# A change to a kernel

A Trainium2 kernel in raw Bass. Each change is traced through the code before it is run; then its result is given, and at the end why.

## The inputs

From the reference program:

~~~python
D_MODEL = 1024
BATCH = 1
SEQ = 256
DEPTH = 2
GRID_W = 64
HEAD_DIM = 64
EPS = 1e-6
ROPE_THETA = 10000.0
Q_BLOCK = 128
NEG_INF = -1e30
NA_HEADS = 4
NA_WIN_ROWS = 8
NA_WIN_COLS = 16
GQA_Q_HEADS = 6
GQA_KV_HEADS = 2
DIL_GROUPS = ((128, 1), (512, 4), (2048, 16))
DIL_HEADS_PER_GROUP = 2
DIL_HEADS = len(DIL_GROUPS) * DIL_HEADS_PER_GROUP
QA_W = NA_HEADS * HEAD_DIM
QB_W = GQA_Q_HEADS * HEAD_DIM
QC_W = DIL_HEADS * HEAD_DIM
KA_W = NA_HEADS * HEAD_DIM
KB_W = GQA_KV_HEADS * HEAD_DIM
KC_W = DIL_HEADS * HEAD_DIM
Q_W = QA_W + QB_W + QC_W
KV_W = KA_W + KB_W + KC_W
N_BRANCHES = 3
GATE_W = N_BRANCHES * D_MODEL
IN_W = Q_W + 2 * KV_W + GATE_W
BR_A = NA_HEADS * HEAD_DIM
BR_B = GQA_Q_HEADS * HEAD_DIM
BR_C = DIL_HEADS_PER_GROUP * HEAD_DIM
BRANCH_W = BR_A + BR_B + BR_C
FFN_DIM = 2816
N_EXPERTS = 8
TOP_K = 2
EXPERT_DIM = 3584
kernel_name = 'hybrid_gated_mixer_encoder'
_drawn_inputs = setup_inputs
def setup_inputs(seed: int = 0) -> dict:
    key = jax.random.key(seed)
    ks = jax.random.split(key, 12)
    n_dense = (DEPTH + 1) // 2
    n_moe = DEPTH // 2
    f32 = jnp.float32
    nrm = jax.random.normal
    x = nrm(ks[0], (BATCH, SEQ, D_MODEL), f32)
    norm_gains = 1.0 + 0.1 * nrm(ks[1], (DEPTH, 2, D_MODEL), f32)
    w_in = nrm(ks[2], (DEPTH, D_MODEL, IN_W), f32) * D_MODEL ** -0.5
    qk_gains = 1.0 + 0.1 * nrm(ks[3], (DEPTH, 3, 2, HEAD_DIM), f32)
    na_rpb = 0.1 * nrm(ks[4], (DEPTH, NA_HEADS, 2 * NA_WIN_ROWS - 1, 2 * NA_WIN_COLS - 1), f32)
    branch_scale = jnp.concatenate([
        jnp.full((BR_A,), BR_A ** -0.5, f32),
        jnp.full((BR_B,), BR_B ** -0.5, f32),
        jnp.full((BR_C,), BR_C ** -0.5, f32)])
    w_branch = nrm(ks[5], (DEPTH, BRANCH_W, D_MODEL), f32) * branch_scale[None, :, None]
    w_out = nrm(ks[6], (DEPTH, D_MODEL, D_MODEL), f32) * D_MODEL ** -0.5
    ffn_w_gu = nrm(ks[7], (n_dense, D_MODEL, 2 * FFN_DIM), f32) * D_MODEL ** -0.5
    ffn_w_down = nrm(ks[8], (n_dense, FFN_DIM, D_MODEL), f32) * FFN_DIM ** -0.5
    moe_router = nrm(ks[9], (n_moe, D_MODEL, N_EXPERTS), f32) * D_MODEL ** -0.5
    moe_w_gu = nrm(ks[10], (n_moe, N_EXPERTS, D_MODEL, 2 * EXPERT_DIM), f32) * D_MODEL ** -0.5
    moe_w_down = nrm(ks[11], (n_moe, N_EXPERTS, EXPERT_DIM, D_MODEL), f32) * EXPERT_DIM ** -0.5
    return {'x': x, 'norm_gains': norm_gains, 'w_in': w_in, 'qk_gains': qk_gains,
            'na_rpb': na_rpb, 'w_branch': w_branch, 'w_out': w_out,
            'ffn_w_gu': ffn_w_gu, 'ffn_w_down': ffn_w_down, 'moe_router': moe_router,
            'moe_w_gu': moe_w_gu, 'moe_w_down': moe_w_down}
def setup_inputs(seed=0):
    import zlib
    import numpy as np
    out = dict(_drawn_inputs(seed))
    spreads = {}
    factors = {}
    for name, (base, spread) in spreads.items():
        noise = np.random.default_rng([zlib.crc32(name.encode()), seed]).standard_normal(out[name].shape)
        drawn = base * np.exp(spread * noise) if base else spread * noise
        out[name] = __import__('jax').numpy.asarray(drawn.astype(out[name].dtype))
    for name, factor in factors.items():
        out[name] = (out[name] * factor).astype(out[name].dtype)
    return out
~~~

## The kernel

This version passes the check below. Parts that the changes do not touch are left out, as marked.

~~~python
from contextlib import ExitStack
import numpy as np
import concourse.bass as bass
from concourse import mybir
F32 = mybir.dt.float32
F32R = mybir.dt.float32r
I32 = mybir.dt.int32
ALU = mybir.AluOpType
ACT = mybir.ActivationFunctionType
AX_X = mybir.AxisListType.X
P = 128
SEQ, D_MODEL, DEPTH = 256, 1024, 2
BLOCKS = SEQ // P
DC = D_MODEL // P
HEAD = 64
GRID_W = 64
GRID_ROWS = SEQ // GRID_W
EPS = 1e-6
SCALE = HEAD ** -0.5
NEG = -1e30
NA_HEADS, NA_WIN_ROWS, NA_WIN_COLS = 4, 8, 16
RPB_ROWS, RPB_COLS = 2 * NA_WIN_ROWS - 1, 2 * NA_WIN_COLS - 1
GQA_Q, GQA_KV = 6, 2
GQA_REP = GQA_Q // GQA_KV
DIL_GROUPS = ((128, 1), (512, 4), (2048, 16))
DIL_PER_GROUP = 2
DIL_HEADS = len(DIL_GROUPS) * DIL_PER_GROUP
Q_HEADS = NA_HEADS + GQA_Q + DIL_HEADS
K_HEADS = NA_HEADS + GQA_KV + DIL_HEADS
QK_HEADS = Q_HEADS + K_HEADS
Q_W, KV_W = Q_HEADS * HEAD, K_HEADS * HEAD
QK_W = Q_W + KV_W
QKV_W = Q_W + 2 * KV_W
GATE_W = 3 * D_MODEL
BRANCH_W = (NA_HEADS + GQA_Q + DIL_PER_GROUP) * HEAD
OC = BRANCH_W // P
FFN = 2816
EXPERTS, EXPERT_DIM = 8, 3584
SLOTS = 128
ROUNDS = -(-SEQ // SLOTS)
TILE = 2048
COLS = 512
QKV_TILES = 2 * QKV_W // COLS
GATE_TILES = GATE_W // 256
BRANCH_TILES = D_MODEL // 256
OUT_TILES = DC // 2
FFN_COLS = 256
FFN_STEPS = FFN // FFN_COLS
FBLOCKS = EXPERT_DIM // COLS
JB = COLS // P
MOE_TILES = 6 * FBLOCKS
DENSE_RING = 6
MOE_RING = 14
HI_RING = 3
SCATTER_BANKS = (2, 3, 6, 7)
C_IDENT = 0
C_TRI = C_IDENT + P
C_ONES = C_TRI + P
C_IOTA = C_ONES + P
C_IOTA8 = C_IOTA + SLOTS
C_BAND = C_IOTA8 + EXPERTS
C_MOD4 = C_BAND + BLOCKS * SEQ
C_MOD16 = C_MOD4 + 4
C_COLM = C_MOD16 + 16
C_ROPE = C_COLM + GRID_W
C_END = C_ROPE + 2 * 2 * BLOCKS * HEAD
# ... lines 67 to 82 left out
UNITS = softmax_units()
NU = len(UNITS)
SCORE_TILES = [(u, g) for u, unit in enumerate(UNITS) for g in range(len(unit[0]))]
NS = len(SCORE_TILES)
MASKED_TILES = [i for i, (u, g) in enumerate(SCORE_TILES) if UNITS[u][3] != "B"]
QKT_PAIRS = QK_HEADS // 4
QKT_BANKS = (6, 7, 2, 3)
GATE_PAIRS = GATE_W // (2 * P)
EARLY_PAIRS = 2
GATE_CHUNKS = [3, 3, 2, 2, 2] + [1] * (NU + 1 - 5)
GATE_AT = [range(2 * EARLY_PAIRS + sum(GATE_CHUNKS[:u]), 2 * EARLY_PAIRS + sum(GATE_CHUNKS[:u + 1])) for u in range(NU + 1)]
# ... lines 94 to 110 left out
def moe_tiles():
    tiles = []
    for f in range(FBLOCKS):
        tiles += [("g", f, 0), ("g", f, 1), ("u", f, 0), ("u", f, 1)]
        if f:
            tiles += [("d", f - 1, 0), ("d", f - 1, 1)]
    return tiles + [("d", FBLOCKS - 1, 0), ("d", FBLOCKS - 1, 1)]
DENSE = dense_tiles()
MOE = moe_tiles()
ND = len(DENSE)
PLACE = {t: n for n, t in enumerate(DENSE)}
WIDTH = [OC * 256 if kind == "branch" else TILE for kind, _, _ in DENSE] + [TILE] * len(MOE)
MOE_PLACE = {t: j for j, t in enumerate(MOE)}
def build(nc, x_in, norm_gains, w_in, qk_gains, na_rpb, w_branch, w_out, ffn_w_gu, ffn_w_down,
# ... lines 125 to 135 left out
    with ExitStack() as ctx:
        def sb(name, cols, dt=F32, scope=ctx):
            return scope.enter_context(nc.sbuf_tensor(name, [P, cols], dt))
        def sb_split(name, cols):
            with ExitStack() as scope:
                raw = sb(name, cols, F32, scope)
            return raw, sb(name + "_lo", cols, F32R)
        def sem(name):
            return ctx.enter_context(nc.semaphore(name))
        bank = [ctx.enter_context(nc.psum_tensor(f"bank{i}", [P, 512], F32)) for i in range(8)]
# ... lines 146 to 190 left out
        def pair(hi, lo, n, inner):
            return [v[:, 0:n].rearrange("p (c t) -> p c t", t=inner) for v in (hi, lo)]
# ... lines 193 to 215 left out
        rsum = exp_rsum[:, :].rearrange("p (u b) -> p u b", b=BLOCKS)
        ident = cst[:, C_IDENT:C_IDENT + P]
        tri = cst[:, C_TRI:C_TRI + P]
        ones = cst[:, C_ONES:C_ONES + P]
# ... lines 220 to 228 left out
        def cut(n):
            at[0] += n
            return moe_area[:, at[0] - n:at[0]]
# ... lines 232 to 237 left out
        def route_tile(i):
            return route[:, i * BLOCKS * EXPERTS:(i + 1) * BLOCKS * EXPERTS].rearrange("p (b e) -> p b e", b=BLOCKS)
        lg, eq, cand, is_first, lg2, is_second, sel, gate, rank, gate_t, rank_t = [route_tile(i) for i in range(11)]
        rank_x, gate_x = [v.rearrange("p b e -> p (b e)").rearrange("p (e b) -> p e b", b=BLOCKS) for v in (rank_t, gate_t)]
        def pick_tile(i):
            return pick[:, i * BLOCKS:(i + 1) * BLOCKS]
# ... lines 244 to 251 left out
        gainT_done, gainT_ready = sem("gainT_done"), sem("gainT_ready")
# ... lines 253 to 285 left out
        OVER = ROUNDS > 1
        def used(layer, kind, i):
            return PLACE[(kind, layer, i)] + 1
        def moe_used(item, j):
            return item * MOE_TILES + (ND + j + 1)
        def ffn_bank(s, g):
            return bank[g] if s == 0 else bank[4 + 2 * (s % 2) + g]
        def o_place(u):
            col = UNITS[u][2]
            return slice(col % P, col % P + HEAD), col // P
        def moe_slot(j):
            return slot_order[j % MOE_RING]
        def split_hi(act, n, landed, raw, free):
            act.wait_ge(*landed)
            if free is not None:
                act.wait_ge(w_used, free)
            nc.scalar.copy(hi_slot[n % HI_RING][:, 0:WIDTH[n]], raw[:, 0:WIDTH[n]]).then_inc(hi_ready, 1)
        def split_lo(eng, n, slot, hi_count, begun=False):
            eng.wait_ge(hi_ready, hi_count)
            cols = slice(WIDTH[n] // 2 if begun else 0, WIDTH[n])
            raw, hi, lo = [v[:, cols] for v in (raw_slot[slot], hi_slot[n % HI_RING], lo_slot[slot])]
            eng.tensor_tensor(lo, raw, hi, ALU.subtract).then_inc(lo_ready, 1)
        class Splitter:
            def __init__(self, eng, part):
                self.eng, self.part, self.next, self.next_moe, self.begun = eng, part, 0, 0, False
            def dense(self, upto):
                for n in range(self.next, min(upto, ND)):
                    slot = n % DENSE_RING
                    if self.part == "hi":
                        split_hi(self.eng, n, (slot_landed[slot], 16 * (n // DENSE_RING + 1)), raw_slot[slot],
                                 n - HI_RING + 1 if n >= HI_RING else None)
                    else:
                        split_lo(self.eng, n, slot, n + 1, self.begun)
                    self.next, self.begun = n + 1, False
            def dense_half(self, upto):
                self.dense(upto - 1)
                n = self.next
                if n < upto and not self.begun:
                    self.eng.wait_ge(hi_ready, n + 1)
                    cols = slice(0, WIDTH[n] // 2)
                    self.eng.tensor_tensor(lo_slot[n % DENSE_RING][:, cols], raw_slot[n % DENSE_RING][:, cols],
                                           hi_slot[n % HI_RING][:, cols], ALU.subtract)
                    self.begun = True
            def moe(self, item, upto):
                for j in range(self.next_moe, min(upto, MOE_TILES)):
# ... lines 331 to 340 left out
        def passes(eng, first_picks, body, next_round=None):
            def one_round(first_item):
                first_picks(first_item)
                with eng.Fori(0, EXPERTS - 1) as e:
                    body(first_item + e, e, True)
                body(first_item + (EXPERTS - 1), EXPERTS - 1, False)
            one_round(0)
# ... lines 348 to 358 left out
                def rows(w):
                    return w.rearrange("(c p) n -> p c n", p=P)
# ... lines 361 to 404 left out
            def load_first(before, e):
                for j in range(MOE_RING):
                    sp.wait_ge(w_used, moe_used(before, MOE_TILES - MOE_RING + j))
                    load_tile(j, e)
            def load_rest(item, e):
                for j in range(MOE_RING, MOE_TILES):
                    sp.wait_ge(w_used, moe_used(item, j - MOE_RING))
                    load_tile(j, e)
            def load_round(first_item):
                with sp.Fori(0, EXPERTS - 1) as e:
                    load_rest(first_item + e, e)
                    load_first(first_item + e, e + 1)
                load_rest(first_item + (EXPERTS - 1), EXPERTS - 1)
# ... lines 418 to 438 left out
        def _(pool):
            steps = [0]
            def own(ins):
                steps[0] += 1
                ins.then_inc(pool_step, 1)
                pool.wait_ge(pool_step, steps[0])
            own(nc.gpsimd.memset(neg_half[:, :], -0.5))
            def load_bias(layer):
                table = na_rpb[layer, 0:1, 0, 0:1]
                for b in range(BLOCKS):
                    for half in range(P // GRID_W):
                        r = b * (P // GRID_W) + half
                        for head in range(NA_HEADS):
                            offset = (layer * NA_HEADS + head) * RPB_ROWS * RPB_COLS \
                                + (NA_WIN_ROWS - GRID_ROWS + r) * RPB_COLS + NA_WIN_COLS - GRID_W
                            src = bass.AP(table.tensor, offset,
                                          [[1, GRID_W], [RPB_COLS, GRID_ROWS], [1, GRID_W]])
                            dst = bias[half * GRID_W:(half + 1) * GRID_W, b, head, :]
                            pool.dma_start(dst.rearrange("p (r c) -> p r c", c=GRID_W), src)\
                                .then_inc(bias_loaded, 16)
            def norm_power(k):
                for b in range(BLOCKS):
                    first, second = [sumsq[:, 2 * b + half:2 * b + half + 1] for half in range(2)]
                    pool.wait_ge(sumsq_done, 2 * BLOCKS * k + 2 * b + 2)
                    own(nc.gpsimd.tensor_scalar(first, first, second, EPS, ALU.add, ALU.add))
                    nc.gpsimd.tensor_tensor(rstd[:, b:b + 1], first, neg_half[:, 0:1], ALU.pow).then_inc(rstd_ready, 1)
            def head_power(layer, lo, hi, pieces):
                pool.wait_ge(ss_done, 8 * layer + pieces)
                v = ss[:, :, lo:hi]
                own(nc.gpsimd.tensor_scalar(v, v, 1.0 / HEAD, EPS, ALU.mult, ALU.add))
                half = neg_half[:, 0:BLOCKS * (hi - lo)].rearrange("p (b h) -> p b h", b=BLOCKS)
                nc.gpsimd.tensor_tensor(hr[:, :, lo:hi], v, half, ALU.pow).then_inc(head_rstd_ready, 1)
# ... lines 471 to 493 left out
            def bias_mask(layer):
                pool.wait_ge(bias_loaded, 16 * BLOCKS * 2 * NA_HEADS * (layer + 1))
                v = bias_sb[:, :].rearrange("p (n c) -> p n c", c=GRID_W)
                nc.gpsimd.tensor_tensor(v, v, colmask.unsqueeze(1).broadcast_to([P, v.shape[1], GRID_W]),
                                        ALU.add).then_inc(bias_ready, 1)
# ... lines 499 to 519 left out
            def norm_squares(k):
                for b in range(BLOCKS):
                    if k == 0:
                        act.wait_ge(x_loaded[b], 16)
                    for half in range(2):
                        if k:
                            act.wait_ge(x_ready, 4 * (k - 1) + 2 * b + half + 1)
                            act.wait_ge(rstd_ready, BLOCKS * k)
                        cols = slice(half * 512, (half + 1) * 512)
                        nc.scalar.activation(h[:, b, cols], x[:, b, cols], ACT.Square, scale=D_MODEL ** -0.5,
                                             accum_out=sumsq[:, 2 * b + half:2 * b + half + 1]).then_inc(sumsq_done, 1)
            def hT_hi(k):
                for c in range(DC):
                    if c < 4:
                        act.wait_ge(xT_done, 4 * k + c + 1)
                    else:
                        act.wait_ge(hT_ready, DC * k + c - 3)
                    if k == 0 and c == 0:
                        act.wait_ge(gainT_ready, 1)
                    nc.scalar.activation(hT[k % 2][0][:, c, :], bank[4 + c % 4][:, c // 4 * SEQ:(c // 4 + 1) * SEQ],
                                         ACT.Copy, scale=gains[:, k, c:c + 1]).then_inc(hT_hi_ready, 1)
# ... lines 541 to 564 left out
            def gate_out(layer, p):
                last_tile = used(layer, "gate", p)
                split.dense(last_tile + 1)
                act.wait_ge(w_used, last_tile)
                nc.scalar.copy(gatesT[:, 2 * p:2 * p + 2, :].rearrange("p i t -> p (i t)"),
                               bank[4 + p % 2][:, :]).then_inc(gate_copied, 1)
# ... lines 571 to 584 left out
            def probT_out(layer, u):
                for g in range(len(UNITS[u][0])):
                    s = SCORE_TILES.index((u, g))
                    act.wait_ge(probT_done, NS * layer + s + 1)
                    if g == 0 and NU * layer + u:
                        act.wait_ge(pv_done, NU * layer + u)
                    nc.scalar.copy(probT[:, 2 * g:2 * g + 2, :].rearrange("p c t -> p (c t)"),
                                   bank[6 + s % 2][:, :]).then_inc(probT_ready, 1)
            def oT_hi_part(layer, u):
                rows, chunk = o_place(u)
                act.wait_ge(pv_done, NU * layer + u + 1)
                nc.scalar.copy(oT[0][rows, chunk, :], bank[3][rows, 0:SEQ]).then_inc(oT_hi_ready, 1)
            def sigmoid(layer, m):
                v = gatesT[:, m:3 * DC:DC, :]
                nc.scalar.activation(v, v, ACT.Sigmoid).then_inc(sigmoid_done, 1)
            def merged_hi_part(layer, m):
                act.wait_ge(merged_sum, DC * layer + m + 1)
                nc.scalar.copy(mergedT[0][:, m, :], gate_sum[m % 2]).then_inc(merged_hi_ready, 1)
# ... lines 603 to 662 left out
            def picked_hi_part(item):
                for g in range(2):
                    act.wait_ge(picked_done, item * 2 + (g + 1))
                    nc.scalar.copy(pickedT[0][:, 4 * g:4 * g + 4, :].rearrange("p c t -> p (c t)"),
                                   bank[4 + g][:, :]).then_inc(picked_hi, 1)
            def first_picks(item):
                split.moe(item, 3)
                picked_hi_part(item)
            def expert(item, e, more):
                def act_hi_part(f):
                    act.wait_ge(actT_done, item * FBLOCKS + f + 1)
                    if f >= 2:
                        act.wait_ge(w_used, moe_used(item, MOE_PLACE[("d", f - 2, 1)]))
                    nc.scalar.copy(actT[0][:, f % 2].rearrange("p j t -> p (j t)"), bank[6][:, :]).then_inc(act_hi, 1)
# ... lines 677 to 700 left out
        def _(dve):
            steps = [0]
            def own(ins):
                steps[0] += 1
                ins.then_inc(dve_step, 1)
                dve.wait_ge(dve_step, steps[0])
# ... lines 707 to 724 left out
            def head_sums(layer, i):
                n, b = i // 2, i % 2
                heads = min(8, QK_HEADS - 8 * n)
                dve.wait_ge(square_done, 8 * layer + i + 1)
                nc.vector.tensor_reduce(ss[:, b, 8 * n:8 * n + heads],
                                        square[i % 2][:, 0:heads * HEAD].rearrange("p (h d) -> p h d", d=HEAD),
                                        AX_X, ALU.add).then_inc(ss_done, 1)
# ... lines 732 to 769 left out
            def masked_scores(layer, u):
                tiles, _, _, kind = UNITS[u]
                n = len(tiles) * SEQ
                if kind != "B":
# ... lines 774 to 796 left out
                    nc.vector.tensor_reduce(nmax[:, u, :], score_area[:, 0:BLOCKS * n].rearrange("p (b k) -> p b k", b=BLOCKS),
                                            AX_X, ALU.max, negate=True).then_inc(max_ready, 1)
                else:
                    s = SCORE_TILES.index((u, 0))
                    dve.wait_ge(score_done, NS * layer + s + 1)
                    own(nc.vector.tensor_reduce(nmax[:, u, :], bank[s % 3][:, :].rearrange("p (b k) -> p b k", b=BLOCKS),
                                                AX_X, ALU.max, negate=True))
                    nc.vector.tensor_scalar(nmax[:, u, :], nmax[:, u, :], SCALE, None, ALU.mult).then_inc(max_ready, 1)
            def normalise(layer, u):
                n = len(UNITS[u][0]) * SEQ
                dve.wait_ge(exp_done, NU * layer + u + 1)
                own(nc.vector.reciprocal(rsum[:, u, :], esum[:, u, :]))
                for b in range(BLOCKS):
                    v = prob_area[:, b * n:(b + 1) * n]
                    last = nc.vector.tensor_scalar(v, v, rsum[:, u, b:b + 1], None, ALU.mult)
                last.then_inc(prob_ready, 1)
            def oT_lo_part(layer, u):
                rows, chunk = o_place(u)
                dve.wait_ge(oT_hi_ready, NU * layer + u + 1)
                nc.vector.tensor_tensor(oT[1][rows, chunk, :], bank[3][rows, 0:SEQ], oT[0][rows, chunk, :],
                                        ALU.subtract).then_inc(oT_ready, 1)
# ... lines 818 to 833 left out
            def merged_lo_part(layer, m):
                dve.wait_ge(merged_hi_ready, DC * layer + m + 1)
                nc.vector.tensor_tensor(mergedT[1][:, m, :], gate_sum[m % 2], mergedT[0][:, m, :], ALU.subtract)\
                    .then_inc(merged_ready, 1)
            def split_router():
                dve.wait_ge(router_loaded, 16)
                nc.vector.tensor_copy(router_hi[:, :], router_sb[:, :]).then_inc(router_hi_ready, 1)
                dve.wait_ge(router_hi_ready, 1)
                nc.vector.tensor_tensor(router_lo[:, :], router_sb[:, :], router_hi[:, :], ALU.subtract).then_inc(router_ready, 1)
            def add_residual(k, last_tile):
                for i in range(4):
                    if i < 3:
                        dve.wait_ge(residual_done, 3 * k + i + 1)
                    else:
                        dve.wait_ge(w_used, last_tile)
                    v = x[:, i // 2, (i % 2) * 512:(i % 2 + 1) * 512]
                    nc.vector.tensor_tensor(v, v, bank[i][:, :], ALU.add).then_inc(x_ready, 1)
# ... lines 851 to 884 left out
                    merge(layer, m + 1)
                    if not last:
                        split.dense(used(layer, "branch", m // 2) + 2)
                    merged_lo_part(layer, m)
                    merged_lo_part(layer, m + 1)
                last_tile = used(layer, "out", OUT_TILES - 1)
                split.dense(last_tile + 1)
                add_residual(2 * layer, last_tile)
                norm_apply(2 * layer + 1)
                if layer % 2 == 0:
                    for s in range(FFN_STEPS):
                        up_tile = used(layer // 2, "u", s)
                        split.dense(up_tile + 2)
                        if layer == 0 and s == 0:
                            split_router()
                        dve.wait_ge(ffn_silu_done, s + 1)
                        dve.wait_ge(w_used, up_tile)
                        own(nc.vector.tensor_tensor(ffn_act[s % 2], ffn_act[s % 2], ffn_bank(s, 1)[:, :], ALU.mult))
                        if s >= 2:
                            dve.wait_ge(w_used, used(layer // 2, "d", s - 2))
                        hi, lo = [v[:, s % 2].rearrange("p j t -> p (j t)") for v in ffn_actT]
                        own(nc.vector.tensor_copy(hi, ffn_act[s % 2]))
                        nc.vector.tensor_tensor(lo, ffn_act[s % 2], hi, ALU.subtract).then_inc(ffn_act_ready, 1)
                    last_tile = used(layer // 2, "d", FFN_STEPS - 1)
                    split.dense(last_tile + 1)
                    add_residual(2 * layer + 1, last_tile)
            v0, i0, v1, i1, gap, ex, den, w0, w1 = [pick_tile(i) for i in range(9)]
            def spread(v):
                return v.unsqueeze(2).broadcast_to([P, BLOCKS, EXPERTS])
            def greatest(logits, value, index, onehot):
                own(nc.vector.tensor_reduce(value, logits, AX_X, ALU.max))
                own(nc.vector.tensor_tensor(eq, logits, spread(value), ALU.is_ge))
                own(nc.vector.scalar_tensor_tensor(out=cand, in0=eq, scalar=-float(EXPERTS),
                                                   in1=iota8.unsqueeze(1).broadcast_to([P, BLOCKS, EXPERTS]),
                                                   op0=ALU.mult, op1=ALU.add))
                own(nc.vector.tensor_reduce(index, cand, AX_X, ALU.min))
                own(nc.vector.tensor_tensor(onehot, cand, spread(index), ALU.is_equal))
            dve.wait_ge(logitsT_done, 1)
            nc.vector.tensor_copy(logitsT, bank[0][0:EXPERTS, 0:SEQ]).then_inc(logitsT_ready, 1)
            dve.wait_ge(logits_done, 1)
            own(nc.vector.tensor_copy(lg, bank[0][:, SEQ:SEQ + BLOCKS * EXPERTS].rearrange("p (b e) -> p b e", b=BLOCKS)))
            greatest(lg, v0, i0, is_first)
            own(nc.vector.scalar_tensor_tensor(out=lg2, in0=is_first, scalar=-3e38, in1=lg, op0=ALU.mult, op1=ALU.add))
            greatest(lg2, v1, i1, is_second)
            nc.vector.tensor_tensor(gap, v1, v0, ALU.subtract).then_inc(gap_ready, 1)
            nc.vector.tensor_tensor(sel, is_first, is_second, ALU.add).then_inc(sel_ready, 1)
            dve.wait_ge(gap_exp, 1)
            own(nc.vector.tensor_scalar(den, ex, 1.0, None, ALU.add))
            own(nc.vector.reciprocal(w0, den))
            own(nc.vector.tensor_tensor(w1, ex, w0, ALU.mult))
            own(nc.vector.tensor_tensor(is_first, is_first, spread(w0), ALU.mult))
            own(nc.vector.tensor_tensor(is_second, is_second, spread(w1), ALU.mult))
            own(nc.vector.tensor_tensor(gate, is_first, is_second, ALU.add))
            nc.vector.tensor_copy(gate_x, gate.rearrange("p b e -> p e b")).then_inc(banks_read, 4)
            dve.wait_ge(rank_done, 1)
            own(nc.vector.scalar_tensor_tensor(out=rank, in0=bank[1][:, 0:BLOCKS * EXPERTS].rearrange("p (b e) -> p b e", b=BLOCKS),
                                               scalar=1000.0, in1=sel, op0=ALU.add, op1=ALU.mult))
            own(nc.vector.tensor_scalar(rank_x, rank.rearrange("p b e -> p e b"), -1000.0, None, ALU.add))
            nc.vector.tensor_reduce(most[:, 0:1], bank[1][:, BLOCKS * EXPERTS:(BLOCKS + 1) * EXPERTS],
                                    AX_X, ALU.max).then_inc(most_ready, 1)
            def over_slots(v):
                return v.unsqueeze(2).broadcast_to([P, BLOCKS, SLOTS])
            def choose_tokens(item, e):
                nc.vector.tensor_tensor(choose, iota.unsqueeze(1).broadcast_to([P, BLOCKS, SLOTS]),
                                        over_slots(rank_x[:, e, :]), ALU.is_equal).then_inc(choose_ready, 1)
            def weigh_tokens(item, e):
                dve.wait_ge(choose_ready, item + 1)
                nc.vector.tensor_tensor(weigh, choose, over_slots(gate_x[:, e, :]), ALU.mult).then_inc(weigh_ready, 1)
            def picked_lo_part(item, g):
                hi, lo = [v[:, 4 * g:4 * g + 4, :].rearrange("p c t -> p (c t)") for v in pickedT]
                dve.wait_ge(picked_hi, item * 2 + (g + 1))
                nc.vector.tensor_tensor(lo, bank[4 + g][:, :], hi, ALU.subtract).then_inc(picked_ready, 1)
            def first_picks(item):
                choose_tokens(item, 0)
                split.moe(item, 1)
                picked_lo_part(item, 0)
                split.moe(item, 2)
                picked_lo_part(item, 1)
                weigh_tokens(item, 0)
                split.moe(item, 3)
            def expert(item, e, more):
                def act_product(f):
                    up_tile = MOE_PLACE[("u", f, 1)]
                    split.moe(item, up_tile + 1 + 2)
                    dve.wait_ge(silu_done, item * FBLOCKS + f + 1)
                    dve.wait_ge(w_used, moe_used(item, up_tile))
                    nc.vector.tensor_tensor(moe_act[f % 2], moe_act[f % 2], bank[3][:, :], ALU.mult).then_inc(act_ready, 1)
                def act_split(f):
                    if f < FBLOCKS - 1:
                        split.moe(item, MOE_PLACE[("g", f + 1, 1)] + 1 + 2)
                    hi, lo = [v[:, f % 2].rearrange("p j t -> p (j t)") for v in actT]
                    dve.wait_ge(act_hi, item * FBLOCKS + f + 1)
                    nc.vector.tensor_tensor(lo, bank[6][:, :], hi, ALU.subtract).then_inc(actT_ready, 1)
                def add_rows(first, end):
                    for i in range(first, end):
                        dve.wait_ge(scattered, item * 4 + (i + 1))
                        v = x[:, i // 2, (i % 2) * 512:(i % 2 + 1) * 512]
                        nc.vector.tensor_tensor(v, v, bank[SCATTER_BANKS[i]][:, :], ALU.add).then_inc(banks_read, 1)
                for f in range(FBLOCKS):
                    if f:
                        act_split(f - 1)
                    act_product(f)
                    if f == 0:
                        dve.wait_ge(placeT_done, item + 1)
                        nc.vector.tensor_copy(placeT[:, :], bank[7][:, 0:SEQ])
                        nc.vector.tensor_reduce(slot_weight, bank[7][:, SEQ:], AX_X, ALU.add).then_inc(placeT_ready, 1)
                    if f == 1 and more:
                        choose_tokens(item + 1, e + 1)
                    if f == 3 and more:
                        weigh_tokens(item + 1, e + 1)
                split.moe(item, MOE_PLACE[("d", FBLOCKS - 2, 0)] + 1 + 2)
                act_split(FBLOCKS - 1)
                split.moe(item, MOE_TILES)
                if more:
                    split.moe(item + 1, 2)
                dve.wait_ge(placeT_ready, item + 1)
                for g in range(2):
                    col = slice(g * 512, (g + 1) * 512)
                    dve.wait_ge(y_hi_ready, item * 2 + (g + 1))
                    nc.vector.scalar_tensor_tensor(out=y_lo[:, col], in0=bank[g][:, :], scalar=slot_weight,
                                                   in1=y_hi[:, col], op0=ALU.mult, op1=ALU.subtract).then_inc(y_ready, 1)
                for g in range(2):
                    if more:
                        picked_lo_part(item + 1, g)
                    add_rows(g, g + 1)
                if more:
                    split.moe(item + 1, 3)
                add_rows(2, 4)
            def next_round(r):
                nc.vector.tensor_scalar(rank_t, rank_t, -float(SLOTS), None, ALU.add).then_inc(expert_rank, 1)
                dve.wait_ge(expert_rank, r)
            passes(dve, first_picks, expert, next_round)
            dve.drain().then_inc(x_final, 1)
        @block.tensor
        def _(pe):
            def parts(n, slot, c, width):
                return [v[:, 0:width].rearrange("p (c n) -> p c n", c=c) for v in (hi_slot[n % HI_RING], lo_slot[slot])]
            def dense_tile(kind, layer, i, chunks):
                n = PLACE[(kind, layer, i)]
                pe.wait_ge(lo_ready, n + 1)
                return parts(n, n % DENSE_RING, chunks, WIDTH[n])
            def moe_tile(item, kind, f, half, chunks):
                j = MOE_PLACE[(kind, f, half)]
                n = ND + j
                pe.wait_ge(lo_ready, item * MOE_TILES + (n + 1))
                return parts(n, moe_slot(j), chunks, TILE)
            def product(place, lhs, rhs, first, last):
                nc.tensor.matmul(place, lhs[0], rhs[0], start=first, stop=False)
                nc.tensor.matmul(place, lhs[0], rhs[1], start=False, stop=False)
                return nc.tensor.matmul(place, lhs[1], rhs[0], start=False, stop=last)
            def norm_transposes(k):
                if k == 0:
                    pe.wait_ge(ident_loaded, 16)
                    pe.wait_ge(gains_loaded, 16)
                    rows = 2 * DEPTH * DC
                    nc.tensor.transpose(bank[0][:, 0:rows], gain_rows[0:rows, :], ident[0:rows, 0:rows]).then_inc(gainT_done, 1)
                for b in range(BLOCKS):
                    for c in range(DC):
                        if c % 4 == 0:
                            pe.wait_ge(h_ready, 2 * BLOCKS * k + 2 * b + c // 4 + 1)
                        last = nc.tensor.transpose(bank[4 + c % 4][:, (c // 4) * SEQ + b * P:(c // 4) * SEQ + (b + 1) * P],
                                                   h[:, b, c * P:(c + 1) * P], ident)
                        if b == BLOCKS - 1 and c >= 4:
                            last.then_inc(xT_done, 1)
            def project(out_ap, lhs, rhs, n):
                for c in range(n):
                    last = nc.tensor.matmul(out_ap, lhs(c), rhs(c), start=(c == 0), stop=(c == n - 1))
                return last
            def scores(layer, u):
                for g, (qc, kc, half) in enumerate(UNITS[u][0]):
                    s = SCORE_TILES.index((u, g))
                    if s >= 3:
                        pu, _ = SCORE_TILES[s - 3]
                        if UNITS[pu][3] == "B":
                            pe.wait_ge(exp_done, NU * layer + pu + 1)
                        else:
                            pe.wait_ge(score_masked, len(MASKED_TILES) * layer + MASKED_TILES.index(s - 3) + 1)
                    rows = slice(half * HEAD, (half + 1) * HEAD)
                    for b in range(BLOCKS):
                        last = nc.tensor.matmul(bank[s % 3][:, b * SEQ:(b + 1) * SEQ], qkT[rows, qc, b * P:(b + 1) * P],
                                                qkT[rows, kc, :], start=True, stop=True)
                    last.then_inc(score_done, 1)
            def prob_transposes(layer, u):
                tiles = UNITS[u][0]
                n = len(tiles) * SEQ
                pe.wait_ge(prob_ready, NU * layer + u + 1)
                for g in range(len(tiles)):
                    s = SCORE_TILES.index((u, g))
                    if s >= 2:
                        pe.wait_ge(probT_ready, NS * layer + s - 1)
                    for kc in range(2):
                        for b in range(BLOCKS):
                            col = b * n + g * SEQ + kc * P
                            last = nc.tensor.transpose(bank[6 + s % 2][:, kc * SEQ + b * P:kc * SEQ + (b + 1) * P],
                                                       prob_area[:, col:col + P], ident)
                    last.then_inc(probT_done, 1)
            def values(layer, u):
                vcols = UNITS[u][1]
                pe.wait_ge(probT_ready, NS * layer + SCORE_TILES.index((u, len(vcols) - 1)) + 1)
                if NU * layer + u:
                    pe.wait_ge(oT_ready, NU * layer + u)
                rows, _ = o_place(u)
                project(bank[3][rows, 0:SEQ],
                        lambda c: v_sb[:, c % 2, vcols[c // 2]:vcols[c // 2] + HEAD],
                        lambda c: probT[:, c, :], 2 * len(vcols)).then_inc(pv_done, 1)
            def attention(layer):
                x_hi, x_lo = hT[0]
                for n in range(QKV_TILES // 2):
                    for half in range(2):
                        w = dense_tile("qkv", layer, 2 * n + half, 4)
                        for b in range(BLOCKS):
                            i = 2 * n + b
                            if i >= 4 and half == 0:
                                pe.wait_ge(qkv_copied, QKV_TILES * layer + i - 3)
                            for c in range(4):
                                rows = 4 * half + c
                                tok = slice(b * P, (b + 1) * P)
                                if n == 0 and b == 0:
                                    pe.wait_ge(hT_ready, DC * 2 * layer + rows + 1)
                                last = product(bank[i % 4][:, :], (x_hi[:, rows, tok], x_lo[:, rows, tok]),
                                               (w[0][:, c, :], w[1][:, c, :]), rows == 0, rows == DC - 1)
                            if half and b == 0:
                                last.then_inc(qkv_done, 1)
                        last.then_inc(w_used, 1)
                gate_w = [None]
                def gates(i):
                    p, j = i // 2, i % 2
                    if j == 0:
                        gate_w[0] = dense_tile("gate", layer, p, DC)
                        if p >= 2:
                            pe.wait_ge(gate_copied, GATE_PAIRS * layer + p - 1)
                    w = gate_w[0]
                    for c in range(DC):
                        last = product(bank[4 + p % 2][:, j * SEQ:(j + 1) * SEQ],
                                       (w[0][:, c, j * P:(j + 1) * P], w[1][:, c, j * P:(j + 1) * P]),
                                       (x_hi[:, c, :], x_lo[:, c, :]), c == 0, c == DC - 1)
                    if j:
                        last.then_inc(w_used, 1)
                for i in range(2 * EARLY_PAIRS):
                    gates(i)
                copied = [(QKT_PAIRS + 1) // 2 * layer, QKT_PAIRS // 2 * layer]
                for g in range(QKT_PAIRS):
                    if g == 0:
                        pe.wait_ge(qk_ready, 4 * layer + 4)
                        pe.wait_ge(qkv_copied, QKV_TILES * (layer + 1))
                    if g >= 4:
                        pe.wait_ge(qkT_ready[g % 2], copied[g % 2] + g // 2 - 1)
                    for c in range(2):
                        for b in range(BLOCKS):
                            last = nc.tensor.transpose(bank[QKT_BANKS[g % 4]][:, c * SEQ + b * P:c * SEQ + (b + 1) * P],
                                                       qk_sb[:, b, (2 * g + c) * P:(2 * g + c + 1) * P], ident)
                    last.then_inc(qkT_done, 1)
                pe.wait_ge(qkT_ready[0], (QKT_PAIRS + 1) // 2 * (layer + 1))
                pe.wait_ge(qkT_ready[1], QKT_PAIRS // 2 * (layer + 1))
                for u in range(NU + 1):
                    if u:
                        prob_transposes(layer, u - 1)
                    if u < NU:
                        scores(layer, u)
                    gates(GATE_AT[u][0])
                    if u:
                        values(layer, u - 1)
                    for i in GATE_AT[u][1:]:
                        gates(i)
                pe.wait_ge(gate_copied, GATE_PAIRS * (layer + 1))
                pe.wait_ge(oT_ready, NU * (layer + 1) - 1)
                chunks = ((0, 2), (2, 5), (5, 6))
                def branch(n):
                    w = dense_tile("branch", layer, n, OC)
                    for j in range(2):
                        m = 2 * n + j
                        if m >= 2:
                            pe.wait_ge(y_read, DC * layer + m - 1)
                        places = (bank[4 + 2 * j][:, 0:SEQ], bank[4 + 2 * j][:, SEQ:2 * SEQ], bank[5 + 2 * j][:, 0:SEQ])
                        for i in (0, 2, 1):
                            place, (lo, hi) = places[i], chunks[i]
                            for c in range(lo, hi):
                                if m == 0 and c == o_place(NU - 1)[1]:
                                    pe.wait_ge(oT_ready, NU * (layer + 1))
                                last = product(place, (w[0][:, c, j * P:(j + 1) * P], w[1][:, c, j * P:(j + 1) * P]),
                                               (oT[0][:, c, :], oT[1][:, c, :]), c == lo, c == hi - 1)
                        last.then_inc(w_used if j else y_done, 1)
                def project_out(n):
                    w = dense_tile("out", layer, n, 2)
                    pe.wait_ge(merged_ready, DC * layer + 2 * n + 2)
                    rows_product(mergedT, w, (2 * n, 2 * n + 1), n == 0, n == OUT_TILES - 1)
                for n in range(BRANCH_TILES):
                    branch(n)
                    if n:
                        project_out(n - 1)
                project_out(OUT_TILES - 1)
            def rows_product(actT, w, chunks, first, last):
                for i in range(4):
                    tok, col = slice(i // 2 * P, (i // 2 + 1) * P), slice(i % 2 * 512, (i % 2 + 1) * 512)
                    for j in range(2):
                        ins = product(bank[i][:, :], (actT[0][:, chunks[j], tok], actT[1][:, chunks[j], tok]),
                                      (w[0][:, j, col], w[1][:, j, col]), first and j == 0, last and j == 1)
                    if last and i < 3:
                        ins.then_inc(residual_done, 1)
                ins.then_inc(w_used, 1)
            def dense_ffn(layer):
                def gate_up(s):
                    for g, kind in enumerate("gu"):
                        w = dense_tile(kind, layer, s, DC)
                        if s >= 2 and g == 0:
                            pe.wait_ge(ffn_act_ready, s - 1)
                        for j in range(2):
                            for c in range(DC):
                                if s == 0 and g == 0 and j == 0:
                                    pe.wait_ge(hT_ready, DC * (2 * layer + 1) + c + 1)
                                last = product(ffn_bank(s, g)[:, j * SEQ:(j + 1) * SEQ],
                                               (w[0][:, c, j * P:(j + 1) * P], w[1][:, c, j * P:(j + 1) * P]),
                                               (hT[1][0][:, c, :], hT[1][1][:, c, :]), c == 0, c == DC - 1)
                        last.then_inc(w_used, 1)
                def down(s):
                    w = dense_tile("d", layer, s, 2)
                    pe.wait_ge(ffn_act_ready, s + 1)
                    act = [v.rearrange("p s j t -> p (s j) t") for v in ffn_actT]
                    rows_product(act, w, (2 * (s % 2), 2 * (s % 2) + 1), s == 0, s == FFN_STEPS - 1)
                for s in range(FFN_STEPS):
                    gate_up(s)
                    if s:
                        down(s - 1)
                down(FFN_STEPS - 1)
            for layer in range(DEPTH):
                norm_transposes(2 * layer)
                attention(layer)
                norm_transposes(2 * layer + 1)
                if layer % 2 == 0:
                    dense_ffn(layer)
            pe.wait_ge(router_ready, 1)
            for c in range(DC):
                pe.wait_ge(hT_ready, DC * (2 * DEPTH - 1) + c + 1)
                last = product(bank[0][0:EXPERTS, 0:SEQ], [v[:, c, :] for v in router_parts],
                               [v[:, c, :] for v in hT[1]], c == 0, c == DC - 1)
            last.then_inc(logitsT_done, 1)
            pe.wait_ge(logitsT_ready, 1)
            for b in range(BLOCKS):
                last = nc.tensor.transpose(bank[0][:, SEQ + b * EXPERTS:SEQ + (b + 1) * EXPERTS],
                                           logitsT[:, b * P:(b + 1) * P], ident[0:EXPERTS, 0:EXPERTS])
            last.then_inc(logits_done, 1)
            pe.wait_ge(sel_ready, 1)
            sel = route_tile(6)
            nc.tensor.matmul(bank[1][:, 0:EXPERTS], tri, sel[:, 0, :], start=True, stop=True)
            nc.tensor.matmul(bank[1][:, EXPERTS:2 * EXPERTS], ones, sel[:, 0, :], start=True, stop=False)
            nc.tensor.matmul(bank[1][:, EXPERTS:2 * EXPERTS], tri, sel[:, 1, :], start=False, stop=True)
            nc.tensor.matmul(bank[1][:, 2 * EXPERTS:3 * EXPERTS], ones, sel[:, 0, :], start=True, stop=False)
            nc.tensor.matmul(bank[1][:, 2 * EXPERTS:3 * EXPERTS], ones, sel[:, 1, :], start=False, stop=True).then_inc(rank_done, 1)
            def gather(item):
                pe.wait_ge(choose_ready, item + 1)
                for c in range(DC):
                    for b in range(BLOCKS):
                        last = nc.tensor.matmul(bank[4 + c // 4][:, (c % 4) * SLOTS:(c % 4 + 1) * SLOTS],
                                                h[:, b, c * P:(c + 1) * P], choose[:, b, :],
                                                start=(b == 0), stop=(b == BLOCKS - 1))
                    if c % 4 == 3:
                        last.then_inc(picked_done, 1)
            def first_picks(item):
                pe.wait_ge(h_scaled, BLOCKS)
                gather(item)
            def expert(item, e, more):
                def up(kind, f):
                    for half in range(2):
                        w = moe_tile(item, kind, f, half, 4)
                        if f == 0 and kind == "g":
                            pe.wait_ge(picked_ready, item * 2 + half + 1)
                        if f == 0 and half == 0:
                            pe.wait_ge(banks_read, item * 4 + 1 + "gu".index(kind))
                        if f and half == 0:
                            if kind == "g":
                                pe.wait_ge(silu_done, item * FBLOCKS + f)
                            else:
                                pe.wait_ge(act_ready, item * FBLOCKS + f)
                        for c in range(4):
                            rows = 4 * half + c
                            last = product(bank[2 + "gu".index(kind)][:, :], (pickedT[0][:, rows, :], pickedT[1][:, rows, :]),
                                           (w[0][:, c, :], w[1][:, c, :]), rows == 0, rows == DC - 1)
                        last.then_inc(w_used, 1)
                def act_transposes(f):
                    pe.wait_ge(act_ready, item * FBLOCKS + f + 1)
                    if f:
                        pe.wait_ge(actT_ready, item * FBLOCKS + f)
                    else:
                        pe.wait_ge(banks_read, item * 4 + 3)
                    for j in range(JB):
                        last = nc.tensor.transpose(bank[6][:, j * P:(j + 1) * P], moe_act[f % 2][:, j * P:(j + 1) * P], ident)
                    last.then_inc(actT_done, 1)
                def down(f, half):
                    w = moe_tile(item, "d", f, half, 2)
                    if half == 0:
                        pe.wait_ge(actT_ready, item * FBLOCKS + f + 1)
                    for i in range(2):
                        for c in range(2):
                            j = 2 * half + c
                            last = product(bank[i][:, :], (actT[0][:, f % 2, j, :], actT[1][:, f % 2, j, :]),
                                           (w[0][:, c, i * 512:(i + 1) * 512], w[1][:, c, i * 512:(i + 1) * 512]),
                                           f == 0 and j == 0, f == FBLOCKS - 1 and j == JB - 1)
                    last.then_inc(w_used, 1)
                for f in range(FBLOCKS):
                    up("g", f)
                    if f:
                        act_transposes(f - 1)
                    up("u", f)
                    if f == 0:
                        pe.wait_ge(banks_read, item * 4 + 4)
                        pe.wait_ge(weigh_ready, item + 1)
                        for i, table in enumerate((choose, weigh)):
                            for b in range(BLOCKS):
                                last = nc.tensor.transpose(bank[7][:, i * SEQ + b * P:i * SEQ + (b + 1) * P], table[:, b, :], ident)
                        last.then_inc(placeT_done, 1)
                    else:
                        down(f - 1, 0)
                        if f == FBLOCKS - 1:
                            act_transposes(f)
                        down(f - 1, 1)
                down(FBLOCKS - 1, 0)
                down(FBLOCKS - 1, 1)
                if more:
                    gather(item + 1)
                for i in range(4):
                    if i < 2:
                        pe.wait_ge(y_ready, item * 2 + i + 1)
                    for y in (y_hi, y_lo):
                        last = nc.tensor.matmul(bank[SCATTER_BANKS[i]][:, :], placeT[:, (i // 2) * P:(i // 2 + 1) * P],
                                                y[:, (i % 2) * 512:(i % 2 + 1) * 512], start=y is y_hi, stop=y is y_lo)
                    last.then_inc(scattered, 1)
            passes(pe, first_picks, expert)
def constant_table():
    t = np.zeros((P, C_END), np.float32)
    p = np.arange(P)
    t[:, C_IDENT:C_IDENT + P] = np.eye(P)
    t[:, C_TRI:C_TRI + P] = p[:, None] < p[None, :]
    t[:, C_ONES:C_ONES + P] = 1
    t[:, C_IOTA:C_IOTA + SLOTS] = np.arange(SLOTS)
    t[:, C_IOTA8:C_IOTA8 + EXPERTS] = np.arange(EXPERTS)
    k = np.arange(SEQ)
    side = DIL_GROUPS[0][0] // 2
    for b in range(BLOCKS):
        near = np.abs(k[None, :] - (b * P + p)[:, None]) <= side
        t[:, C_BAND + b * SEQ:C_BAND + (b + 1) * SEQ] = np.where(near, 0, NEG)
    t[:, C_MOD4:C_MOD16] = np.where(np.arange(4)[None, :] == (p % 4)[:, None], 0, NEG)
    t[:, C_MOD16:C_COLM] = np.where(np.arange(16)[None, :] == (p % 16)[:, None], 0, NEG)
    c, kc = (p % GRID_W)[:, None], np.arange(GRID_W)[None, :]
    start = np.clip(c - NA_WIN_COLS // 2, 0, GRID_W - NA_WIN_COLS)
    t[:, C_COLM:C_ROPE] = np.where((kc >= start) & (kc < start + NA_WIN_COLS), 0, NEG)[:, ::-1]
    rope = np.zeros((P, 2, 2, BLOCKS, HEAD), np.float32)
    def angles(pos, dim):
        freq = (np.float32(10000.0) ** (-np.arange(0, dim, 2, dtype=np.float32) / np.float32(dim))).astype(np.float32)
        return pos.astype(np.float32)[:, None] * freq[None, :]
    for b in range(BLOCKS):
        pos = b * P + p
        row, col, line = angles(pos // GRID_W, HEAD // 2), angles(pos % GRID_W, HEAD // 2), angles(pos, HEAD)
        for r, parts in enumerate(([row, row, col, col], [line, line])):
            rope[:, r, 0, b] = np.cos(np.concatenate(parts, 1))
            sign = np.concatenate([np.full(a.shape, -1.0 if i % 2 == 0 else 1.0) for i, a in enumerate(parts)], 1)
            rope[:, r, 1, b] = sign * np.sin(np.concatenate(parts, 1))
    t[:, C_ROPE:C_END] = rope.reshape(P, -1)
    return t
_INS = ["x", "norm_gains", "w_in", "qk_gains", "na_rpb", "w_branch", "w_out", "ffn_w_gu", "ffn_w_down",
        "moe_router", "moe_w_gu", "moe_w_down"]
def kernel(**inputs):
    import concourse.bacc as bacc
    from concourse.bass_utils import run_bass_kernel_spmd
    nc = bacc.Bacc("TRN2", target_bir_lowering=False, num_devices=1)
    arrays, args = {}, []
    for name in _INS:
        a = np.ascontiguousarray(inputs[name])
        if name == "x":
            a = a.reshape(SEQ, D_MODEL)
        if name == "na_rpb":
            a = np.ascontiguousarray(a[..., ::-1, ::-1])
        arrays[f"in_{name}"] = a
    arrays["in_constants"] = constant_table()
    for name, a in arrays.items():
        args.append(nc.dram_tensor(name, a.shape, mybir.dt.from_np(a.dtype), kind="ExternalInput").ap())
    out = nc.dram_tensor("out_x", (SEQ, D_MODEL), F32, kind="ExternalOutput").ap()
    build(nc, *args, out)
    r = run_bass_kernel_spmd(nc, [arrays], core_ids=[0])
    return r.results[0]["out_x"].reshape(1, SEQ, D_MODEL)
~~~

## The check

Each version is built for the chip and then run in the instruction-level simulator with its race detector on. The run must end, and the outputs must be finite and agree with the reference within bounds. A version can fail by a data race, a semaphore race, a deadlock, NaN or inf, wrong values, a read of memory that it has not written, or a refusal by the build. The simulator fills memory that was never written with NaN and refuses most reads of bytes that still belong to an earlier tile.

## Change 1, to the kernel above

~~~diff
--- before.py
+++ after.py
@@ -1032,13 +1032,19 @@
                 nc.tensor.matmul(place, lhs[0], rhs[0], start=first, stop=False)
                 nc.tensor.matmul(place, lhs[0], rhs[1], start=False, stop=False)
                 return nc.tensor.matmul(place, lhs[1], rhs[0], start=False, stop=last)
+            def keep_clocked(n, spare):
+                for _ in range(n):
+                    nc.tensor.matmul(bank[spare][:, 0:P], ident, ident, start=True, stop=True)
             def norm_transposes(k):
                 if k == 0:
                     pe.wait_ge(ident_loaded, 16)
+                    keep_clocked(2, 7)
                     pe.wait_ge(gains_loaded, 16)
                     rows = 2 * DEPTH * DC
                     nc.tensor.transpose(bank[0][:, 0:rows], gain_rows[0:rows, :], ident[0:rows, 0:rows]).then_inc(gainT_done, 1)
                 for b in range(BLOCKS):
+                    if k:
+                        keep_clocked(3 if b else 4, 0 if b else 7)
                     for c in range(DC):
                         if c % 4 == 0:
                             pe.wait_ge(h_ready, 2 * BLOCKS * k + 2 * b + c // 4 + 1)
@@ -1046,6 +1052,7 @@
                                                    h[:, b, c * P:(c + 1) * P], ident)
                         if b == BLOCKS - 1 and c >= 4:
                             last.then_inc(xT_done, 1)
+                keep_clocked(*((3, 0) if k else (7, 2)))
             def project(out_ap, lhs, rhs, n):
                 for c in range(n):
                     last = nc.tensor.matmul(out_ap, lhs(c), rhs(c), start=(c == 0), stop=(c == n - 1))
@@ -1223,6 +1230,7 @@
                 last = nc.tensor.transpose(bank[0][:, SEQ + b * EXPERTS:SEQ + (b + 1) * EXPERTS],
                                            logitsT[:, b * P:(b + 1) * P], ident[0:EXPERTS, 0:EXPERTS])
             last.then_inc(logits_done, 1)
+            keep_clocked(11, 3)
             pe.wait_ge(sel_ready, 1)
             sel = route_tile(6)
             nc.tensor.matmul(bank[1][:, 0:EXPERTS], tri, sel[:, 0, :], start=True, stop=True)
@@ -1230,6 +1238,7 @@
             nc.tensor.matmul(bank[1][:, EXPERTS:2 * EXPERTS], tri, sel[:, 1, :], start=False, stop=True)
             nc.tensor.matmul(bank[1][:, 2 * EXPERTS:3 * EXPERTS], ones, sel[:, 0, :], start=True, stop=False)
             nc.tensor.matmul(bank[1][:, 2 * EXPERTS:3 * EXPERTS], ones, sel[:, 1, :], start=False, stop=True).then_inc(rank_done, 1)
+            keep_clocked(4, 3)
             def gather(item):
                 pe.wait_ge(choose_ready, item + 1)
                 for c in range(DC):
~~~

### Trace

1. Hunks in order.
 - New `keep_clocked(n, spare)`: n fp32 matmuls, `ident` by `ident`, into `bank[spare][:, 0:P]`, start and stop set, no semaphore.
 - `norm_transposes(0)`: 2 into bank 7 after `ident_loaded`.
 - `norm_transposes(k)`, k=1..3: 4 into bank 7 before b=0, 3 into bank 0 before b=1.
 - End of `norm_transposes`: 7 into bank 2 for k=0, 3 into bank 0 otherwise.
 - After `logits_done`: 11 into bank 3. After `rank_done`: 4 into bank 3.

2. Operands. `ident` is `cst[:, C_IDENT:C_IDENT + P]`, 128x128 fp32 in SBUF. The output is 128 fp32 columns, 512 bytes, inside one 2 KiB bank. Plain fp32 matmuls already exist (`tri, sel`). The first use follows `pe.wait_ge(ident_loaded, 16)`, and `ident` serves transposes to the end, so it stays intact. Legal and written.

3. k=0. Bank 7 has had no user. The gain transpose goes to bank 0, which k=0 does not touch. The transposes fill banks 4..7 after the first two fillers, so none of their data is overwritten. Seven fillers then hit bank 2, while ACT reads banks 4..7 in `hT_hi(0)` and the gain read concerns bank 0. Bank 2's next PE use is qkv i=2, whose first product has start at `rows == 0`. No overlap.

4. k=1, b=0, bank 7, issued with no new wait right after `project_out(3)`. Who last read bank 7? `branch` with j=1 writes banks 6 and 7; the last is m=7. PE does not wait on `y_read` for m=7. Does anything order merge(7)'s read? `project_out(3)` waits `merged_ready >= 8*layer + 8`. That comes from `merged_lo_part(7)`, after `merged_hi_ready`, after ACT's `merged_sum >= 8*layer + 8`. The body of `merge` is left out; `gate_sum` is the sum merged from the branches, so its completion follows the reads feeding it. The printed chain closes k=1, and k=3 with layer 1.

5. k=2, b=0, bank 7. `ffn_bank(s,1)` is bank 1 for s=0, bank 7 for odd s, bank 5 for even s. The last s is 10, in banks 4 and 5; bank 7 was last read at s=9 by the DVE product under `own`, before the 10th `ffn_act_ready`. `down(10)` waited for `s + 1` = 11. Closed.

6. Bank 0 before b=1: does the filler destroy a residual sum not yet added? For k=1, `add_residual(0, ..)` reads bank 0 at i=0 and increments `x_ready` to 1. ACT's square for b=0, half=0 waits `4*(k-1)+1` = 1. Pool's `norm_power` waits `sumsq_done >= 4*1+2` = 6, then gives `rstd_ready`. PE's b=0 transposes waited `h_ready` up to 4k+2, and only then is the b=1 filler reached. `norm_apply` is left out, but DVE calls it after `add_residual`, and h needs the rstd. So bank 0 was read before b=0's h exists. For k=2 the counts are `x_ready >= 5`, for k=3 `>= 9`, matching four increments per residual. Placing this filler before b=0 would have been a race; its position at b=1 avoids it.

7. Closing fillers in bank 0 for k>0. No result is live there: next come ffn gate s=0 (k=1), qkv i=0 (k=2), and router logits (k=3), each beginning with a start matmul from the same engine. The Trainium skill states that matmuls complete in program order, and that `first_mm` clears bits for the whole bank; no accumulation group is open in bank 0 then.

8. Bank 3 after `logits_done`. Its last reader is `add_residual(2, ..)` i=3, raising `x_ready` to 12. ACT's square for k=3, b=1, half=1 waits 8+4 = 12. PE has waited `hT_ready` through 32 for the router, which needs b=1 normalised and transposed. So the read has ended. DVE meanwhile reads bank 0, another bank.

9. Bank 3 after `rank_done`. DVE reads bank 1. Rank groups live in bank 1, untouched. Bank 3 is next started by `up("u", 0)` at `rows == 0`, on PE itself. The fillers lie outside `passes`, so no later item repeats them over scatter sums in bank 3.

10. Neighbours and counts. No wait or increment is added or removed. `w_used`, `xT_done`, and `rank_done` remain attached to their own instructions, and fillers precede no dependent read of their output. No new blocking, hence no cycle.

11. Weighing. The riskiest access is the bank 0 filler before b=1, closed by `act.wait_ge(x_ready, 4 * (k - 1) + 2 * b + half + 1)` feeding `h_ready`; next is bank 7 at k=1, closed by the `merged_ready` wait. What remains uncertain is only the unseen `merge` and `norm_apply`. The forecast is a pass.

Verdict before the run: it passes the check (chance of passing: 94 in 100).

### Result

The version passed the check. It also gave the right result on a Trainium2 chip.

## Why change 1 passed

A near version failed with a data race:

~~~text
PsumBankConflict: PSUM bank conflict (core 0): PE WRITE(bank0) and the earlier DVE READ(bank0) both use PSUM bank 0, partitions 0-31, and nothing orders them: the earlier instruction is DVE instruction #5 and engine PE is only synchronized with DVE instructions through #4.
Prior Instruction I-3082 : DVE TensorCopy wait:S[gainT_done]>=1 out=[dt.float32@gainT_set:[[32, 128], [1, 32]]] in=[dt.float32@bank0_set:[[512, 128], [1, 32]]]  update:S[gainT_ready]++1
[cut]
~~~

From that version to this one:

~~~diff
--- before.py
+++ after.py
@@ -1053,5 +1053,5 @@
                         if b == BLOCKS - 1 and c >= 4:
                             last.then_inc(xT_done, 1)
-                keep_clocked(3 if k else 7, 0)
+                keep_clocked(*((3, 0) if k else (7, 2)))
             def project(out_ap, lhs, rhs, n):
                 for c in range(n):
~~~

The most fragile place is the closing filler of `norm_transposes(0)`. The gain transpose leaves 2 * 2 * 8 = 32 columns in bank 0, and DVE copies them out after `gainT_done`. PE meets no wait on `gainT_ready` before the seven fillers. Its `h_ready` waits evidently do not cover the copy either: the message says PE is synchronized with DVE only through instruction #4, and the copy is #5.

The line that keeps it right is `keep_clocked(*((3, 0) if k else (7, 2)))`, which sends the k=0 fillers to bank 2. The near version had `keep_clocked(3 if k else 7, 0)`. The message names PE WRITE(bank0) against DVE TensorCopy I-3082 reading `bank0_set`. Each filler also writes columns 0 to 127, over the 32 gain columns.

Without fillers, PE's next write to bank 0 is qkv i=0, behind `hT_ready`. ACT's first `hT_hi(0)` waits `act.wait_ge(gainT_ready, 1)`; the increments of `hT_ready` are left out, so that chain is likely, not printed in full.

The deciding rule is the message's: two engines on one bank and the same partitions need an order. The Trainium skill's page "PSUM — Partial Sum Buffer" agrees and calls a TensorE write beside a VectorE read a hardware error. This version gave the right result on a chip; the near version on a chip is not run.

The trace in hindsight. The forecast was right. Step 3 decided it: "the gain read concerns bank 0" while the seven fillers hit bank 2. It did not say that nothing orders PE after that read, and step 11 ranked the b=1 filler as riskiest instead.

Recounted: `x_ready` 1, 5, 9 and 12, `sumsq_done` 6, `merged_ready` 8 for layer 0, `ffn_act_ready` 11, `hT_ready` 32 all hold. Steps 4 and 6 rested on the left-out `merge` and `norm_apply`, and step 8 on the latter; the pass settles those doubts for the checker, and the chip run gave a right result.

To carry over. When dummy matmuls are added to keep TensorE busy, check for each call and each value of k that the spare bank's last read by another engine is already behind a wait PE has met, small one-time reads such as the gain copy included.
